# A change to a kernel

A Trainium2 kernel in Tile for eight cores. Each change is traced through the code before it is run; then its result is given, and at the end why.

## The inputs

From the reference program:

~~~python
D_MODEL = 1024
BATCH = 1
SEQ = 1024
DEPTH = 1
CHUNK = 64
Q_BLOCK = 128
SPARSE_Q_BLOCK = 64
D_MIX = D_MODEL
A_HEADS = 4
A_QK_DIM = 64
A_V_DIM = 2 * A_QK_DIM
A_WIDTH = A_HEADS * A_V_DIM
A_QK_WIDTH = A_HEADS * 2 * A_QK_DIM
B_HEADS = 8
B_HEAD_DIM = 64
B_WIDTH = B_HEADS * B_HEAD_DIM
IDX_HEADS = 4
IDX_DIM = 64
TOPK_MAX = 256
N_BUCKETS = 32
MAX_DISTANCE = 128
N_BIAS_HEADS = A_HEADS + B_HEADS
EPS = 1e-6
SPLIT_SIZES = (A_QK_WIDTH, A_QK_WIDTH, A_WIDTH, A_WIDTH,
               B_WIDTH, B_WIDTH, B_WIDTH, B_WIDTH,
               IDX_HEADS * IDX_DIM, IDX_DIM, IDX_HEADS)
D_IN_PROJ = sum(SPLIT_SIZES)
kernel_name = "hybrid_diffattn_dsa_streaming_block"
_drawn_inputs = setup_float32
def setup_float32(seed: int = 0) -> dict:
    key = jax.random.key(0)
    ks = jax.random.split(key, 12)
    f32 = jnp.float32
    x = jax.random.normal(ks[0], (BATCH, SEQ, D_MODEL), f32)
    norm_w = 1.0 + 0.01 * jax.random.normal(ks[1], (DEPTH, D_MODEL), f32)
    w_in = jax.random.normal(ks[2], (DEPTH, D_MODEL, D_IN_PROJ), f32) * D_MODEL ** -0.5
    w_out = jax.random.normal(ks[3], (DEPTH, D_MIX, D_MODEL), f32) * D_MIX ** -0.5
    lambda_q1 = 0.1 * jax.random.normal(ks[4], (DEPTH, A_QK_DIM), f32)
    lambda_k1 = 0.1 * jax.random.normal(ks[5], (DEPTH, A_QK_DIM), f32)
    lambda_q2 = 0.1 * jax.random.normal(ks[6], (DEPTH, A_QK_DIM), f32)
    lambda_k2 = 0.1 * jax.random.normal(ks[7], (DEPTH, A_QK_DIM), f32)
    subln_w = 1.0 + 0.01 * jax.random.normal(ks[8], (DEPTH, A_V_DIM), f32)
    rel_bias = 0.5 * jax.random.normal(ks[9], (N_BUCKETS, N_BIAS_HEADS), f32)
    final_norm_w = 1.0 + 0.01 * jax.random.normal(ks[10], (D_MODEL,), f32)
    return {"x": x, "norm_w": norm_w, "w_in": w_in, "w_out": w_out,
            "lambda_q1": lambda_q1, "lambda_k1": lambda_k1,
            "lambda_q2": lambda_q2, "lambda_k2": lambda_k2,
            "subln_w": subln_w, "rel_bias": rel_bias, "final_norm_w": final_norm_w}
def setup_float32(seed=0):
    import zlib
    import numpy as np
    out = dict(_drawn_inputs(seed))
    spreads = {}
    factors = {'norm_w': 6.452,
     'lambda_k1': 5.597,
     'lambda_q2': 5.953,
     'subln_w': 8.0,
     'final_norm_w': 5.843}
    for name, (base, spread) in spreads.items():
        noise = np.random.default_rng([zlib.crc32(name.encode()), seed]).standard_normal(out[name].shape)
        drawn = base * np.exp(spread * noise) if base else spread * noise
        out[name] = __import__('jax').numpy.asarray(drawn.astype(out[name].dtype))
    for name, factor in factors.items():
        out[name] = (out[name] * factor).astype(out[name].dtype)
    return out
def setup_inputs():
    return {k: jnp.asarray(v).astype(jnp.bfloat16) for k, v in setup_float32(0).items()}
~~~

## The kernel

This version passes the check below.

~~~python
import numpy as np
import ml_dtypes
import concourse.bass as bass
from concourse import mybir
F32 = mybir.dt.float32
F16 = mybir.dt.float16
BF = mybir.dt.bfloat16
ACT = mybir.ActivationFunctionType
ALU = mybir.AluOpType
AX = mybir.AxisListType
GROUPS = [list(range(8))]
BUCKET_STEPS = [(-90, 14), (-63, 13), (-45, 12), (-31, 11), (-22, 10), (-15, 9), (-11, 8), (-7, 7), (-6, 6),
                (-5, 5), (-4, 4), (-3, 3), (-2, 2), (-1, 1), (0, 0), (1, 17), (2, 18), (3, 19), (4, 20), (5, 21),
                (6, 22), (7, 23), (8, 24), (12, 25), (16, 26), (23, 27), (32, 28), (46, 29), (64, 30), (91, 31)]
NEG = -60000.0
OFF = dict(aq=0, ak=512, av=1024, ag=1536, bq=2048, bk=2560, bv=3072, bg=3584, idx=4096)
ROUNDS = 7
Z0 = 0.45
OUTER = 33.0
def input_shard_spec():
    return {}
def _bucket_onehot():
    rel = np.arange(-255, 129)
    b = np.full(rel.shape, 15)
    for start, v in BUCKET_STEPS:
        b[rel >= start] = v
    e = np.zeros((32, rel.size), np.float32)
    e[b, np.arange(rel.size)] += 1.0
    e[15, :] -= 1.0
    return e.astype(ml_dtypes.bfloat16)
def _norm_ppf(q):
    from statistics import NormalDist
    return NormalDist().inv_cdf(q)
def _row_table():
    tab = np.zeros((8, 128, 4), np.float32)
    for c in range(8):
        for p in range(128):
            ext = c * 128 + 64 + (64 if p >= 64 else 0)
            q = 1.0 - 256.0 / ext if ext > 256 else 0.02
            tab[c, p] = (ext, 1.0 / ext, _norm_ppf(min(max(q, 0.02), 0.98)) - Z0, 0.0)
    return tab
def kernel(tc, ins, outs):
    nc = tc.nc
    V, S, G, T, D = nc.vector, nc.scalar, nc.gpsimd, nc.tensor, nc.sync
    x, w_in, w_out = ins["x"], ins["w_in"], ins["w_out"]
    out = outs[0]
    eye = np.eye(128, dtype=np.float32)
    c_idf = nc.inline_tensor(eye, "c_idf")
    c_idb = nc.inline_tensor(eye.astype(ml_dtypes.bfloat16), "c_idb")
    c_idh = nc.inline_tensor(np.concatenate([eye, eye[::-1]], 1).astype(np.float16), "c_idh")
    c_oneh = nc.inline_tensor(_bucket_onehot(), "c_oneh")
    c_row = nc.inline_tensor(_row_table(), "c_row")
    c_iota = nc.inline_tensor(np.broadcast_to(np.arange(1024, dtype=np.float16), (128, 1024)).copy(), "c_iota")
    bias_dram = nc.dram_tensor("bias_scratch", [12, 384], F16)
    pid_s = nc.sync.partition_id()
    pid_g = nc.gpsimd.partition_id()
    xr = x[0].rearrange("(t p) d -> t p d", p=128)
    wv = w_in[0].rearrange("(k p) e -> p k e", p=128)
    with tc.sbuf_pool(name="per", bufs=1) as per, tc.sbuf_pool(name="wk", bufs=2) as wk, \
            tc.sbuf_pool(name="sm", bufs=4) as sm, \
            tc.psum_pool(name="ps", bufs=2) as ps, tc.psum_pool(name="pt", bufs=2) as pt, \
            tc.psum_pool(name="po", bufs=2) as po:
        def P(shape, dt, name, tag=None):
            return per.tile(shape, dt, name=name, tag=tag or name)
        idb = P([128, 128], BF, "idb")
        D.dma_start(out=idb[:], in_=c_idb[:, :])
        nw = P([128, 8], BF, "nw")
        D.dma_start(out=nw[:], in_=ins["norm_w"][0].rearrange("(k p) -> p k", p=128))
        wkw = P([128, 8, 68], BF, "wkw")
        D.dma_start(out=wkw[:], in_=wv[:, :, 4352:4420])
        xin = P([128, 8, 1024], BF, "xin", "g_xin")
        for t in range(4):
            D.dma_start(out=xin[:, t, :], in_=xr[t])
        wqi = P([128, 8, 256], BF, "wqi", "g_wqi")
        D.dma_start(out=wqi[:], in_=wv[:, :, 4096:4352])
        xown = P([128, 1024], BF, "xown")
        D.dma_start(out=xown[:], in_=x[0][bass.ds(pid_s * 128, 128), :])
        for t in range(4, 8):
            D.dma_start(out=xin[:, t, :], in_=xr[t])
        idf = P([128, 128], F32, "idf")
        D.dma_start(out=idf[:], in_=c_idf[:, :])
        rowt = P([128, 4], F32, "rowt")
        D.dma_start(out=rowt[:], in_=c_row[bass.ds(pid_s, 1), :, :].rearrange("o p f -> (o p) f"))
        iota = P([128, 1024], F16, "iota")
        D.dma_start(out=iota[:], in_=c_iota[:, :])
        oneh = P([32, 384], BF, "oneh")
        D.dma_start(out=oneh[:], in_=c_oneh[:, :])
        relb = P([32, 12], BF, "relb")
        D.dma_start(out=relb[:], in_=ins["rel_bias"][:, :])
        wraw = P([128, 8, 576], BF, "wraw", "g_wraw")
        for dst, n, off in ((0, 64, pid_s * 64 + OFF["bk"]), (64, 64, pid_s * 64 + OFF["ak"]),
                            (128, 64, pid_s * 64 + OFF["bq"]), (192, 64, pid_s * 64 + OFF["aq"]),
                            (256, 128, (pid_s // 2) * 128 + OFF["av"]), (384, 64, pid_s * 64 + OFF["bv"]),
                            (448, 64, pid_s * 64 + OFF["ag"]), (512, 64, pid_s * 64 + OFF["bg"])):
            D.dma_start(out=wraw[:, :, dst:dst + n], in_=wv[:, :, bass.ds(off, n)])
        idhx = P([128, 256], F16, "idhx")
        D.dma_start(out=idhx[:], in_=c_idh[:, :])
        idh, exh = idhx[:, 0:128], idhx[:, 128:256]
        lamt = P([128, 4, 64], BF, "lamt")
        for i, nme in enumerate(("lambda_q1", "lambda_k1", "lambda_q2", "lambda_k2")):
            D.dma_start(out=lamt[:, i, :], in_=ins[nme][0].partition_broadcast(128))
        subw = P([128, 128], BF, "subw")
        D.dma_start(out=subw[:], in_=ins["subln_w"][0].partition_broadcast(128))
        fnw = P([128, 1024], BF, "fnw")
        D.dma_start(out=fnw[:], in_=ins["final_norm_w"][:].partition_broadcast(128))
        ones = P([128, 128], F32, "ones")
        G.memset(ones[:], 1.0)
        mhalf = P([128, 8], F32, "mhalf")
        G.memset(mhalf[:], -0.5)
        half = P([128, 1], F32, "half")
        G.memset(half[:], 0.5)
        nwf = P([128, 8], F32, "nwf")
        V.tensor_copy(out=nwf[:], in_=nw[:])
        w32 = P([128, 8, 64], F32, "w32", "g_w32")
        wkhl = P([128, 8, 128], BF, "wkhl", "g_wk")
        V.tensor_tensor(out=w32[:], in0=wkw[:, :, 0:64], in1=nwf[:].unsqueeze(2).to_broadcast([128, 8, 64]), op=ALU.mult)
        V.tensor_copy(out=wkhl[:, :, 0:64], in_=w32[:])
        V.tensor_tensor(out=wkhl[:, :, 64:128], in0=w32[:], in1=wkhl[:, :, 0:64], op=ALU.subtract)
        xT = P([128, 8, 1024], BF, "xT", "g_xT")
        ssq = P([128, 8], F32, "ssq")
        rcol = P([128, 8], F32, "rcol")
        rbc = P([128, 1024], F32, "rbc")
        KA = P([128, 1024], F16, "KA", "g_KA")
        KB = P([128, 1024], F16, "KB", "g_KB")
        QA = P([128, 4, 128], F16, "QA")
        QB = P([128, 4, 128], F16, "QB")
        sc = P([128, 1024], F32, "sc")
        gcol = P([128, 1], F32, "gcol")
        iw = P([128, 4], F32, "iw")
        def transposes(src, dst):
            tp = pt.tile([128, 8, 128], BF, name="tp", tag="t")
            for k in range(8):
                T.transpose(tp[:, k, :], src[:, k * 128:(k + 1) * 128], idb[:])
            return tp
        def xtile(t):
            tp = transposes(xin[:, t, :], None)
            V.tensor_copy(out=xT[:, :, t * 128:(t + 1) * 128], in_=tp[:])
            junk = wk.tile([128, 1024], BF, name="junk")
            S.activation(out=junk[:], in_=xin[:, t, :], func=ACT.Square, accum_out=ssq[:, t:t + 1])
        kps = ps.tile([128, 1024], F32, name="s")
        def ik_mm(n):
            for k in range(8):
                T.matmul(kps[:, n * 512:(n + 1) * 512], lhsT=wkhl[:, k, :], rhs=xT[:, k, n * 512:(n + 1) * 512], start=(k == 0), stop=(k == 7))
        def ik_evac(n):
            sl = slice(n * 512, (n + 1) * 512)
            S.activation(out=KA[:, sl], in_=kps[:, sl], func=ACT.Copy, scale=gcol[:])
            S.activation(out=KB[0:64, sl], in_=kps[0:64, sl], func=ACT.Copy, scale=gcol[0:64])
            V.scalar_tensor_tensor(out=KB[64:128, sl], in0=kps[0:64, sl], scalar=gcol[0:64], in1=KA[0:64, sl], op0=ALU.mult, op1=ALU.subtract)
        def scores(n):
            sl = slice(n * 512, (n + 1) * 512)
            for h in range(4):
                lp = po.tile([128, 512], F32, name="o")
                T.matmul(lp[:], lhsT=QA[:, h, :], rhs=KA[:, sl], start=True, stop=False)
                T.matmul(lp[:], lhsT=QB[:, h, :], rhs=KB[:, sl], start=False, stop=True)
                rl = wk.tile([128, 512], F32, name="rl", bufs=3)
                S.activation(out=rl[:], in_=lp[:], func=ACT.Relu)
                if h == 0:
                    V.tensor_scalar(out=sc[:, sl], in0=rl[:], scalar1=iw[:, 0:1], scalar2=None, op0=ALU.mult)
                else:
                    V.scalar_tensor_tensor(out=sc[:, sl], in0=rl[:], scalar=iw[:, h:h + 1], in1=sc[:, sl], op0=ALU.mult, op1=ALU.add)
        for t in range(4):
            xtile(t)
        ik_mm(0)
        junk = wk.tile([128, 1024], BF, name="junk")
        ssqo = P([128, 1], F32, "ssqo")
        S.activation(out=junk[:], in_=xown[:], func=ACT.Square, accum_out=ssqo[:])
        gp = po.tile([128, 512], F32, name="o")
        T.matmul(gp[:, 0:1], lhsT=ones[:], rhs=ssqo[:], start=True, stop=True)
        gm = P([128, 1], F32, "gm")
        V.tensor_scalar(out=gm[:], in0=gp[:, 0:1], scalar1=1.0 / 131072, scalar2=1e-6, op0=ALU.mult, op1=ALU.add)
        G.tensor_tensor(out=gcol[:], in0=gm[:], in1=mhalf[:, 0:1], op=ALU.pow)
        tpo = transposes(xown[:], None)
        xs32 = P([128, 8, 128], F32, "xs32", "g_low")
        xsh = P([128, 8, 128], BF, "xsh", "g_xsh")
        xsl = P([128, 8, 128], BF, "xsl", "g_xsl")
        V.tensor_tensor(out=xs32[:], in0=tpo[:], in1=nwf[:].unsqueeze(2).to_broadcast([128, 8, 128]), op=ALU.mult)
        V.tensor_copy(out=xsh[:], in_=xs32[:])
        V.tensor_tensor(out=xsl[:], in0=xs32[:], in1=xsh[:], op=ALU.subtract)
        qps = po.tile([128, 512], F32, name="o")
        for pr_ in range(2):
            for g, xs in enumerate((xsh, xsl)):
                for k in range(8):
                    T.matmul(qps[:, pr_ * 128:(pr_ + 1) * 128], lhsT=wqi[:, k, pr_ * 128:(pr_ + 1) * 128], rhs=xs[:, k, :], start=(g == 0 and k == 0), stop=(g == 1 and k == 7))
        wps = po.tile([128, 512], F32, name="o")
        for g, xs in enumerate((xsh, xsl)):
            for k in range(8):
                T.matmul(wps[:, 0:4], lhsT=xs[:, k, :], rhs=wkw[:, k, 64:68], start=(g == 0 and k == 0), stop=(g == 1 and k == 7))
        for s_ in range(2):
            src = qps[s_ * 64:(s_ + 1) * 64, 0:256].rearrange("p (a f) -> p a f", a=2)
            for d in range(2):
                dst = QA[d * 64:(d + 1) * 64, s_::2, :]
                if d == 0:
                    V.tensor_scalar(out=dst, in0=src, scalar1=gcol[s_ * 64:(s_ + 1) * 64], scalar2=None, op0=ALU.mult)
                else:
                    S.activation(out=dst, in_=src, func=ACT.Copy, scale=gcol[s_ * 64:(s_ + 1) * 64])
            V.scalar_tensor_tensor(out=QB[0:64, s_::2, :], in0=src, scalar=gcol[s_ * 64:(s_ + 1) * 64], in1=QA[s_ * 64:(s_ + 1) * 64, s_::2, :], op0=ALU.mult, op1=ALU.subtract)
        G.tensor_copy(out=QB[64:128], in_=QA[64:128])
        V.tensor_copy(out=iw[:], in_=wps[:, 0:4])
        ik_evac(0)
        for t in range(4, 8):
            xtile(t)
        ik_mm(1)
        scores(0)
        ik_evac(1)
        scores(1)
        V.tensor_scalar(out=ssq[:], in0=ssq[:], scalar1=1.0 / 1024, scalar2=1e-6, op0=ALU.mult, op1=ALU.add)
        G.tensor_tensor(out=rcol[:], in0=ssq[:], in1=mhalf[:], op=ALU.pow)
        rhalf = P([128, 8], F32, "rhalf")
        G.tensor_scalar(out=rhalf[:], in0=rcol[:], scalar1=0.5, scalar2=0.0, op0=ALU.mult, op1=ALU.add)
        rps = ps.tile([128, 1024], F32, name="s")
        for t in range(8):
            T.matmul(rps[:, t * 128:(t + 1) * 128], lhsT=rcol[:, t:t + 1].to_broadcast([128, 128]), rhs=idf[:], start=True, stop=True)
        S.copy(out=rbc[:], in_=rps[:])
        alw = P([128, 1024], F32, "alw", "g_alw")
        V.tensor_scalar(out=alw[:], in0=iota[:], scalar1=rowt[:, 0:1], scalar2=None, op0=ALU.is_lt)
        pen = P([128, 1024], F32, "pen", "g_pen")
        G.tensor_scalar(out=pen[:], in0=alw[:], scalar1=-1.0, scalar2=1e30, op0=ALU.add, op1=ALU.mult)
        rbm = P([128, 1024], F32, "rbm", "g_rbm")
        G.tensor_tensor(out=rbm[:], in0=alw[:], in1=rbc[:], op=ALU.mult)
        s1, s2 = P([128, 1], F32, "s1"), P([128, 1], F32, "s2")
        V.scalar_tensor_tensor(out=sc[:], in0=sc[:], scalar=1.0, in1=rbm[:], op0=ALU.mult, op1=ALU.mult, accum_out=s1[:])
        junk = wk.tile([128, 1024], BF, name="junk")
        S.activation(out=junk[:], in_=sc[:], func=ACT.Square, accum_out=s2[:])
        V.tensor_tensor(out=sc[:], in0=sc[:], in1=pen[:], op=ALU.add)
        mu, sg_ = P([128, 1], F32, "mu"), P([128, 1], F32, "sg_")
        m2 = P([128, 1], F32, "m2")
        V.tensor_scalar(out=mu[:], in0=s1[:], scalar1=rowt[:, 1:2], scalar2=None, op0=ALU.mult)
        V.scalar_tensor_tensor(out=m2[:], in0=mu[:], scalar=mu[:], in1=mu[:], op0=ALU.mult, op1=ALU.bypass)
        V.scalar_tensor_tensor(out=sg_[:], in0=s2[:], scalar=rowt[:, 1:2], in1=m2[:], op0=ALU.mult, op1=ALU.subtract)
        V.tensor_scalar(out=sg_[:], in0=sg_[:], scalar1=1e-30, scalar2=None, op0=ALU.max)
        G.tensor_tensor(out=sg_[:], in0=sg_[:], in1=half[:], op=ALU.pow)
        lo, t1, nt2 = P([128, 1], F32, "lo"), P([128, 1], F32, "t1"), P([128, 1], F32, "nt2")
        w3 = P([128, 1], F32, "w3")
        b1, b2, c1, c2 = (P([128, 1], F32, n_) for n_ in ("b1", "b2", "c1", "c2"))
        cj = P([128, 1024], BF, "cj")
        V.scalar_tensor_tensor(out=t1[:], in0=sg_[:], scalar=rowt[:, 2:3], in1=mu[:], op0=ALU.mult, op1=ALU.add)
        V.scalar_tensor_tensor(out=nt2[:], in0=sg_[:], scalar=-2 * Z0, in1=t1[:], op0=ALU.mult, op1=ALU.subtract)
        V.scalar_tensor_tensor(out=lo[:], in0=sg_[:], scalar=-OUTER, in1=t1[:], op0=ALU.mult, op1=ALU.add)
        def probe():
            V.tensor_scalar(out=cj[:], in0=sc[:], scalar1=t1[:], scalar2=None, op0=ALU.is_ge, op1=ALU.add, accum_out=c1[:])
            jk = wk.tile([128, 1024], BF, name="junk")
            S.activation(out=jk[:], in_=sc[:], func=ACT.Sign, bias=nt2[:], accum_out=c2[:])
        probe()
        d_ = P([128, 1], F32, "d_")
        V.tensor_scalar(out=b1[:], in0=c1[:], scalar1=256.0, scalar2=None, op0=ALU.is_ge)
        V.tensor_scalar(out=b2[:], in0=c2[:], scalar1=-512.0, scalar2=None, op0=ALU.is_ge)
        V.tensor_tensor(out=d_[:], in0=b1[:], in1=b2[:], op=ALU.subtract)
        V.tensor_scalar(out=w3[:], in0=d_[:], scalar1=(2 * Z0 - OUTER) / 3, scalar2=OUTER / 3, op0=ALU.mult, op1=ALU.add)
        V.tensor_tensor(out=w3[:], in0=w3[:], in1=sg_[:], op=ALU.mult)
        V.tensor_scalar(out=b1[:], in0=b1[:], scalar1=OUTER, scalar2=None, op0=ALU.mult)
        V.scalar_tensor_tensor(out=b1[:], in0=b2[:], scalar=2 * Z0, in1=b1[:], op0=ALU.mult, op1=ALU.add)
        V.scalar_tensor_tensor(out=lo[:], in0=b1[:], scalar=sg_[:], in1=lo[:], op0=ALU.mult, op1=ALU.add)
        for r_ in range(ROUNDS):
            V.tensor_tensor(out=t1[:], in0=lo[:], in1=w3[:], op=ALU.add)
            V.scalar_tensor_tensor(out=nt2[:], in0=w3[:], scalar=-1.0, in1=t1[:], op0=ALU.mult, op1=ALU.subtract)
            probe()
            V.tensor_scalar(out=b1[:], in0=c1[:], scalar1=256.0, scalar2=w3[:], op0=ALU.is_ge, op1=ALU.mult)
            V.tensor_scalar(out=b2[:], in0=c2[:], scalar1=-512.0, scalar2=w3[:], op0=ALU.is_ge, op1=ALU.mult)
            V.scalar_tensor_tensor(out=lo[:], in0=b1[:], scalar=b2[:], in1=lo[:], op0=ALU.add, op1=ALU.add)
            if r_ < ROUNDS - 1:
                V.tensor_scalar(out=w3[:], in0=w3[:], scalar1=1.0 / 3, scalar2=None, op0=ALU.mult)
        hi, nhi = P([128, 1], F32, "hi"), P([128, 1], F32, "nhi")
        V.tensor_tensor(out=hi[:], in0=lo[:], in1=w3[:], op=ALU.add)
        V.tensor_scalar(out=nhi[:], in0=hi[:], scalar1=-1.0, scalar2=None, op0=ALU.mult)
        jk = wk.tile([128, 1024], BF, name="junk")
        chi = P([128, 1], F32, "chi")
        S.activation(out=jk[:], in_=sc[:], func=ACT.Sign, bias=nhi[:], accum_out=chi[:])
        low = P([128, 1024], F32, "low", "g_low")
        V.tensor_scalar(out=low[:], in0=sc[:], scalar1=hi[:], scalar2=-2e30, op0=ALU.is_ge, op1=ALU.mult)
        V.tensor_tensor(out=low[:], in0=low[:], in1=sc[:], op=ALU.add)
        m8 = P([128, 8], F32, "m8")
        V.max(out=m8[:], in_=low[:])
        need = P([128, 1], F32, "need")
        V.tensor_scalar(out=need[:], in0=chi[:], scalar1=-0.5, scalar2=-257.0, op0=ALU.mult, op1=ALU.add)
        V.tensor_scalar(out=need[:], in0=need[:], scalar1=7.0, scalar2=None, op0=ALU.min)
        sel8 = P([128, 8], F32, "sel8")
        thr = P([128, 1], F32, "thr")
        V.scalar_tensor_tensor(out=sel8[:], in0=iota[:, 0:8], scalar=need[:], in1=m8[:], op0=ALU.is_equal, op1=ALU.mult, accum_out=thr[:])
        V.tensor_scalar(out=thr[:], in0=thr[:], scalar1=-1e29, scalar2=None, op0=ALU.max)
        eq = P([128, 1024], F16, "eq", "g_xsh")
        V.tensor_scalar(out=eq[:], in0=sc[:], scalar1=thr[:], scalar2=None, op0=ALU.is_equal)
        nthr = P([128, 1], F32, "nthr")
        G.tensor_scalar(out=nthr[:], in0=thr[:], scalar1=-1.0, scalar2=0.0, op0=ALU.mult, op1=ALU.add)
        sgn = P([128, 1024], BF, "sgn", "g_KA")
        S.activation(out=sgn[:], in_=sc[:], func=ACT.Sign, bias=nthr[:])
        cgt = P([128, 1], F32, "cgt")
        V.tensor_scalar(out=sel8[:], in0=m8[:], scalar1=thr[:], scalar2=None, op0=ALU.is_gt, op1=ALU.add, accum_out=cgt[:])
        V.tensor_scalar(out=chi[:], in0=chi[:], scalar1=0.5, scalar2=512.0, op0=ALU.mult, op1=ALU.add)
        V.tensor_tensor(out=cgt[:], in0=cgt[:], in1=chi[:], op=ALU.add)
        run = P([128, 1024], F16, "run", "g_xsl")
        V.tensor_tensor_scan(out=run[:], data0=eq[:], data1=cj[:], initial=cgt[:], op0=ALU.add, op1=ALU.bypass)
        V.tensor_scalar(out=run[:], in0=run[:], scalar1=256.0, scalar2=None, op0=ALU.is_le)
        wsel = P([128, 1024], BF, "wsel", "g_KB")
        V.tensor_tensor(out=wsel[:], in0=run[:], in1=sgn[:], op=ALU.add)
        msk = P([128, 1024], BF, "msk")
        V.tensor_scalar(out=msk[:], in0=wsel[:], scalar1=1.0, scalar2=-NEG, op0=ALU.is_lt, op1=ALU.mult)
        wall = P([128, 8, 576], F16, "wall")
        for k in range(8):
            V.tensor_scalar(out=wall[:, k, :], in0=wraw[:, k, :], scalar1=nwf[:, k:k + 1], scalar2=None, op0=ALU.mult)
        wo = P([128, 8, 1024], BF, "wo", "g_xin")
        D.dma_start(out=wo[:], in_=w_out[0].rearrange("(k p) e -> p k e", p=128))
        qT, kT = P([128, 1024], F16, "qT"), P([128, 1024], F16, "kT")
        for dst, c0, sc_ in ((kT, 0, 1.0), (qT, 128, 0.125)):
            pp = ps.tile([128, 1024], F32, name="s")
            for n in range(2):
                for k in range(8):
                    T.matmul(pp[:, n * 512:(n + 1) * 512], lhsT=wall[:, k, c0:c0 + 128], rhs=xT[:, k, n * 512:(n + 1) * 512], start=(k == 0), stop=(k == 7))
            V.scalar_tensor_tensor(out=dst[:], in0=pp[:], scalar=sc_, in1=rbc[:], op0=ALU.mult, op1=ALU.mult)
        kAll = P([64, 8, 1024], F16, "kAll")
        qAll = P([64, 8, 128], F16, "qAll")
        with tc.collective(replica_groups=GROUPS, shared_outs=[kAll[:], qAll[:]], sems=2) as cc:
            ra, rb = cc.sems
            ia = cc.remote_dma_broadcast_einops(kAll[:], kT[0:64, :], remote_sem=ra, repeat="R p f -> S p R f")
            ib = cc.remote_dma_broadcast_einops(qAll[:], qT[0:64, :].rearrange("p (s f) -> p s f", s=8), remote_sem=rb, rearrange="R p S f -> S p R f")
            cc.wait_inc(ra, ia, acquire=[kAll[:]])
            cc.wait_inc(rb, ib, acquire=[qAll[:]])
        vv = P([128, 8, 128], F16, "vv")
        vB = P([128, 8, 64], F16, "vB")
        gg = P([128, 8, 128], F16, "gg")
        th = P([128, 8, 128], F16, "th")
        for t in range(8):
            pv = po.tile([128, 512], F32, name="o")
            for k in range(8):
                T.matmul(pv[:, 0:320], lhsT=xT[:, k, t * 128:(t + 1) * 128], rhs=wall[:, k, 256:576], start=(k == 0), stop=(k == 7))
            S.activation(out=vv[:, t, :], in_=pv[:, 0:128], func=ACT.Copy, scale=rcol[:, t:t + 1])
            S.activation(out=vB[:, t, :], in_=pv[:, 128:192], func=ACT.Copy, scale=rcol[:, t:t + 1])
            S.activation(out=gg[:, t, :], in_=pv[:, 192:320], func=ACT.Copy, scale=rcol[:, t:t + 1])
            S.activation(out=th[:, t, :], in_=pv[:, 192:320], func=ACT.Tanh, scale=rhalf[:, t:t + 1])
        vAll = P([128, 8, 512], F16, "vAll", "g_wraw")
        with tc.collective(replica_groups=GROUPS, shared_outs=[vAll[:]], sems=1) as cc:
            (ra,) = cc.sems
            ia = cc.remote_dma_broadcast_einops(vAll[:], vB[:].rearrange("p t f -> p (t f)"), remote_sem=ra, repeat="R p f -> S p R f")
            cc.wait_inc(ra, ia, acquire=[vAll[:]])
        sendA = P([128, 8, 256], F16, "sendA", "g_wqi")
        G.tensor_scalar(out=th[:], in0=th[:], scalar1=1.0, scalar2=0.5, op0=ALU.add, op1=ALU.mult)
        G.tensor_tensor(out=sendA[:, :, 128:256], in0=th[:], in1=gg[:], op=ALU.mult)
        pb = po.tile([128, 512], F32, name="o")
        T.matmul(pb[0:12, 0:384], lhsT=relb[:], rhs=oneh[:], start=True, stop=True)
        bsb = P([12, 384], F16, "bsb")
        S.copy(out=bsb[:], in_=pb[0:12, 0:384])
        D.dma_start(out=bias_dram[:, :], in_=bsb[:])
        hank = P([128, 256], F16, "hank")
        src = bias_dram[bass.ds(pid_s // 2, 1), :]
        D.dma_start(out=hank[:], in_=bass.AP(src.tensor, src.offset, [[1, 128], [1, 256]]))
        G.memset(hank[64:128, 192:256], NEG)
        toep = P([128, 8, 256], F16, "toep", "g_pen")
        bd = bias_dram[:, :]
        hankB = P([128, 8, 256], F16, "hankB", "g_low")
        D.dma_start(out=hankB[:], in_=bass.AP(bd.tensor, 4 * 384, [[1, 128], [384, 8], [1, 256]]))
        for u in range(2):
            sp = ps.tile([128, 1024], F32, name="s")
            for n in range(2):
                h0 = u * 4 + n * 2
                T.matmul(sp[:, n * 512:(n + 1) * 512], lhsT=exh, rhs=hankB[:, h0:h0 + 2, :], start=True, stop=True)
            S.copy(out=toep[:, u * 4:(u + 1) * 4, :], in_=sp[:].rearrange("p (a f) -> p a f", a=4))
        lpr = P([128, 2, 64], F32, "lpr")
        G.tensor_tensor(out=lpr[:], in0=lamt[:, 0::2, :], in1=lamt[:, 1::2, :], op=ALU.mult)
        lsum = P([128, 2], F32, "lsum")
        V.tensor_reduce(out=lsum[:], in_=lpr[:], axis=AX.X, op=ALU.add)
        lexp = P([128, 2], F32, "lexp")
        S.activation(out=lexp[:], in_=lsum[:], func=ACT.Exp)
        nlam = P([128, 1], F32, "nlam")
        V.tensor_scalar(out=nlam[:], in0=lexp[:, 1:2], scalar1=lexp[:, 0:1], scalar2=-0.2, op0=ALU.subtract, op1=ALU.add)
        sw = P([128, 128], F32, "sw")
        G.tensor_scalar(out=sw[:], in0=subw[:], scalar1=0.8, scalar2=0.0, op0=ALU.mult, op1=ALU.add)
        for i in range(8):
            w = (i + 1) * 128
            sp = ps.tile([128, 1024], F32, name="s")
            b0 = max(0, (i - 1) * 128)
            for c0 in range(0, w, 512):
                c1 = min(w, c0 + 512)
                a0, a1 = max(b0, c0), min(w, c1)
                T.matmul(sp[:, c0:c1], lhsT=qT[64:128, i * 128:(i + 1) * 128], rhs=kT[64:128, c0:c1], start=True, stop=a1 <= a0)
                if a1 > a0:
                    h0 = a0 - (i - 1) * 128
                    T.matmul(sp[:, a0:a1], lhsT=exh, rhs=hank[:, h0:h0 + a1 - a0], start=False, stop=True)
            nm = sm.tile([128, 1], F32, name="nm")
            V.tensor_reduce(out=nm[:], in_=sp[:, 0:w], axis=AX.X, op=ALU.max, negate=True)
            pr = wk.tile([128, 1024], F16, name="pr")
            su = sm.tile([128, 1], F32, name="su")
            S.activation(out=pr[:, 0:w], in_=sp[:, 0:w], func=ACT.Exp, bias=nm[:], accum_out=su[:])
            rs = sm.tile([128, 1], F32, name="rs")
            V.reciprocal(out=rs[:], in_=su[:])
            tp = pt.tile([128, 8, 128], F16, name="tp", tag="t")
            for j in range(i + 1):
                T.transpose(tp[:, j, :], pr[:, j * 128:(j + 1) * 128], idh)
            pT = wk.tile([128, 8, 128], F16, name="pT")
            S.copy(out=pT[:, 0:i + 1, :], in_=tp[:, 0:i + 1, :])
            op = po.tile([128, 512], F32, name="o")
            for j in range(i + 1):
                T.matmul(op[:, 0:128], lhsT=pT[:, j, :], rhs=vv[:, j, :], start=(j == 0), stop=(j == i))
            S.activation(out=sendA[:, i, 0:128], in_=op[:, 0:128], func=ACT.Copy, scale=rs[:])
        recvA = P([128, 8, 256], F16, "recvA", "g_rbm")
        with tc.collective(replica_groups=GROUPS, shared_outs=[recvA[:]], sems=1) as cc:
            (ra,) = cc.sems
            ia = cc.remote_dma_broadcast_einops(recvA[:], sendA[:], remote_sem=ra, rearrange="R p S f -> S p R f")
            cc.wait_inc(ra, ia, acquire=[recvA[:]])
        sneg = P([128, 8, 1152], F32, "sneg")
        G.memset(sneg[:, :, 0:128], 0.0)
        for h in range(8):
            sp = ps.tile([128, 1024], F32, name="s")
            for n in range(2):
                T.matmul(sp[:, n * 512:(n + 1) * 512], lhsT=qAll[:, h, :], rhs=kAll[:, h, n * 512:(n + 1) * 512], start=True, stop=True)
            S.activation(out=sneg[:, h, 128:1152], in_=sp[:], func=ACT.Copy, scale=-1.0)
            win = sneg[:, h, bass.ds(pid_g * 128, 256)]
            G.tensor_tensor(out=win, in0=win, in1=toep[:, h, :], op=ALU.subtract)
        ad = P([128, 4, 128], F32, "ad", "g_KA")
        V.scalar_tensor_tensor(out=ad[:], in0=recvA[:, 1::2, 0:128], scalar=nlam[:], in1=recvA[:, 0::2, 0:128], op0=ALU.mult, op1=ALU.add)
        asq = P([128, 4, 128], F32, "asq", "g_KB")
        G.tensor_tensor(out=asq[:], in0=ad[:], in1=ad[:], op=ALU.mult)
        ams = P([128, 4], F32, "ams")
        V.tensor_reduce(out=ams[:], in_=asq[:], axis=AX.X, op=ALU.add)
        V.tensor_scalar(out=ams[:], in0=ams[:], scalar1=1.0 / 128, scalar2=1e-6, op0=ALU.mult, op1=ALU.add)
        G.tensor_tensor(out=ams[:], in0=ams[:], in1=mhalf[:, 0:4], op=ALU.pow)
        gs = P([128, 4, 128], F32, "gs", "g_w32")
        for h in range(4):
            G.tensor_tensor(out=gs[:, h, :].rearrange("p (a b) -> p a b", a=2), in0=recvA[:, 2 * h:2 * h + 2, 128:192],
                            in1=sw[:].rearrange("p (a b) -> p a b", a=2), op=ALU.mult)
        mixA = P([128, 4, 128], F16, "mixA")
        for h in range(4):
            V.scalar_tensor_tensor(out=mixA[:, h, :], in0=ad[:, h, :], scalar=ams[:, h:h + 1], in1=gs[:, h, :], op0=ALU.mult, op1=ALU.mult)
        tpm = pt.tile([128, 8, 128], F16, name="tp", tag="t")
        for h in range(4):
            T.transpose(tpm[:, h, :], mixA[:, h, :], idh)
        mT = P([128, 8, 128], F16, "mT", "g_wk")
        S.copy(out=mT[:, 0:4, :], in_=tpm[:, 0:4, :])
        yp = ps.tile([128, 1024], F32, name="s")
        for n in range(2):
            for k in range(4):
                T.matmul(yp[:, n * 512:(n + 1) * 512], lhsT=mT[:, k, :], rhs=wo[:, k, n * 512:(n + 1) * 512], start=(k == 0), stop=False)
        mixB = P([128, 8, 64], F16, "mixB")
        for h in range(8):
            sw_ = sneg[:, h, 128:1152]
            nm = sm.tile([128, 1], F32, name="nm")
            V.tensor_tensor_reduce(out=sw_, in0=sw_, in1=msk[:], scale=1.0, scalar=3.0e38, op0=ALU.add, op1=ALU.min, accum_out=nm[:])
            pr = wk.tile([128, 1024], F16, name="pr")
            su = sm.tile([128, 1], F32, name="su")
            S.activation(out=pr[:], in_=sw_, func=ACT.Exp, bias=nm[:], scale=-1.0, accum_out=su[:])
            rs = sm.tile([128, 1], F32, name="rs")
            V.reciprocal(out=rs[:], in_=su[:])
            tp = pt.tile([128, 8, 128], F16, name="tp", tag="t")
            for j in range(8):
                T.transpose(tp[:, j, :], pr[:, j * 128:(j + 1) * 128], idh)
            pT = wk.tile([128, 8, 128], F16, name="pT")
            (V.tensor_copy if h % 2 else S.copy)(out=pT[:], in_=tp[:])
            op = po.tile([128, 512], F32, name="o")
            for j in range(8):
                T.matmul(op[:, 0:64], lhsT=pT[:, j, :], rhs=vAll[:, h, j * 64:(j + 1) * 64], start=(j == 0), stop=(j == 7))
            V.scalar_tensor_tensor(out=mixB[:, h, :], in0=op[:, 0:64], scalar=rs[:], in1=recvA[:, h, 192:256], op0=ALU.mult, op1=ALU.mult)
        tpm2 = pt.tile([128, 8, 128], F16, name="tp", tag="t")
        for h in range(4):
            T.transpose(tpm2[:, h, :], mixB[:, 2 * h:2 * h + 2, :].rearrange("p a b -> p (a b)"), idh)
        S.copy(out=mT[:, 4:8, :], in_=tpm2[:, 0:4, :])
        for n in range(2):
            for k in range(4, 8):
                T.matmul(yp[:, n * 512:(n + 1) * 512], lhsT=mT[:, k, :], rhs=wo[:, k, n * 512:(n + 1) * 512], start=False, stop=(k == 7))
        y = P([128, 1024], F32, "y", "g_alw")
        V.tensor_tensor(out=y[:], in0=yp[:], in1=xown[:], op=ALU.add)
        junk = wk.tile([128, 1024], BF, name="junk")
        yss = P([128, 1], F32, "yss")
        S.activation(out=junk[:], in_=y[:], func=ACT.Square, accum_out=yss[:])
        V.tensor_scalar(out=yss[:], in0=yss[:], scalar1=1.0 / 1024, scalar2=1e-6, op0=ALU.mult, op1=ALU.add)
        G.tensor_tensor(out=yss[:], in0=yss[:], in1=mhalf[:, 0:1], op=ALU.pow)
        yo = P([128, 1024], BF, "yo", "g_xsh")
        V.scalar_tensor_tensor(out=yo[:], in0=y[:], scalar=yss[:], in1=fnw[:], op0=ALU.mult, op1=ALU.mult)
        fin = P([128, 8, 1024], BF, "fin", "g_xT")
        with tc.collective(replica_groups=GROUPS, shared_outs=[fin[:]], sems=1) as cc:
            (ra,) = cc.sems
            ia = cc.remote_dma_broadcast_einops(fin[:], yo[:], remote_sem=ra, repeat="R p f -> S p R f")
            cc.wait_inc(ra, ia, acquire=[fin[:]])
        D.dma_start(out=out[0].rearrange("(r p) d -> p r d", p=128), in_=fin[:])
~~~

## The check

Each version is built for the chip and then run in the instruction-level simulator with its race detector on. The run must end, and the outputs must be finite and agree with the reference within bounds. A version can fail by a data race, a semaphore race, a deadlock, NaN or inf, wrong values, a read of memory that it has not written, or a refusal by the build. The simulator fills memory that was never written with NaN and refuses most reads of bytes that still belong to an earlier tile. Tile gives a tile its slot at its first write; tiles of one tag take their slots in the order in which the code first writes them, while other ready work may be reordered; a deadlock over slots is found when the kernel is built.

## Change 1, to the kernel above

~~~diff
--- before.py
+++ after.py
@@ -2,6 +2,8 @@
 import ml_dtypes
 import concourse.bass as bass
 from concourse import mybir
+from concourse.libnrt import PhysicalAddress
+from concourse.replica_groups import get_dma_mask_from_physical, logical_to_physical_core_id
 F32 = mybir.dt.float32
 F16 = mybir.dt.float16
 BF = mybir.dt.bfloat16
@@ -466,6 +468,16 @@
         fin = P([128, 8, 1024], BF, "fin", "g_xT")
         with tc.collective(replica_groups=GROUPS, shared_outs=[fin[:]], sems=1) as cc:
             (ra,) = cc.sems
-            ia = cc.remote_dma_broadcast_einops(fin[:], yo[:], remote_sem=ra, repeat="R p f -> S p R f")
-            cc.wait_inc(ra, ia, acquire=[fin[:]])
-        D.dma_start(out=out[0].rearrange("(r p) d -> p r d", p=128), in_=fin[:])
+            for arm in tc.SwitchCoreId([mybir.EngineType.Pool]):
+                rank = arm.logical % 8
+                node = arm.pa.node_id
+                cores = [logical_to_physical_core_id(arm.logical - rank + r, node) for r in range(8)]
+                masks = [get_dma_mask_from_physical(cores[r], cores[0]) for r in range(8)]
+                if rank:
+                    root = PhysicalAddress.from_phys(cores[0], node_id=node)
+                    cc.remote_dma(fin[:, rank, :], yo[:], remote_sem=ra, pid=root.pnc, routing_id=root.rid, dma_engine_mask=masks[rank])
+                else:
+                    cc.wait_entry_barrier(synchronizes=[fin[:]])
+                    cc.wait_inc(ra, sum(m.bit_count() for m in masks[1:]), acquire=[fin[:]])
+        D.dma_start(out=out[0, 0:128, :], in_=yo[:])
+        D.dma_start(out=out[0, 128:1024, :].rearrange("(r p) d -> p r d", p=128), in_=fin[:, 1:8, :])
~~~

### Trace

1. The hunks, in order.
 - The imports add `PhysicalAddress`, `get_dma_mask_from_physical` and `logical_to_physical_core_id`. No memory is touched.
 - The final collective keeps `fin` (tag `g_xT`), `yo` (tag `g_xsh`) and one semaphore `ra`. The broadcast becomes a per-core switch on the Pool engine.
 - Ranks 1 to 7 issue one `cc.remote_dma` into `fin[:, rank, :]`. Rank 0 issues `wait_entry_barrier` and one `wait_inc`.
 - The last store becomes two: rows 0 to 127 of `out[0]` from `yo`, and rows 128 to 1023 from `fin[:, 1:8, :]`. Both stand outside the switch.

2. Shapes. `fin` is `[128, 8, 1024]` BF, so 8 × 1024 × 2 = 16384 bytes per partition. `xT` has the same shape, dtype and tag, so the slot does not grow. `yo` is `[128, 1024]` BF, as is `fin[:, rank, :]`, so every send has equal sides. No space question arises.

3. Store shapes. `out[0, 128:1024, :]` has 896 rows, and `(r p) d` with p=128 gives r=7. Its source `fin[:, 1:8, :]` is `[128, 7, 1024]`, and the permuted DRAM view is `p r d`. These match. Together with rows 0 to 127 the stores cover 1024 rows once each. The SBUF side takes its partitions from dim 0, as the Trainium skill's SBUF page requires.

4. Trips of the switch.
 - With logical 0: `rank` = 0, `cores` covers logical 0 to 7, and the else arm runs.
 - With logical 3: `arm.logical - rank + r` again runs 0 to 7, the target is `cores[0]`, and the destination is `fin[:, 3, :]`.
 - With logical 7: the destination is `fin[:, 7, :]`.
 The seven destinations are disjoint and lie in core 0's SBUF only. Slot 0 of `fin` is written on no core, and the second store does not read slot 0. That hole is closed by `out=out[0, 0:128, :], in_=yo[:]`.

5. Do the increments on `ra` match the wait? Rank r sends with `dma_engine_mask=masks[rank]`, and the root waits for `sum(m.bit_count() for m in masks[1:])`. If each engine in a mask posts one increment, the seven sends give exactly that sum. The Trainium skill's DMA page describes each participating engine's last descriptor as a strongly ordered +1 that lands after that engine's data. The total is reached only when all seven transfers have posted everything, because nothing else in the printed lines adds to `ra`. A partial set cannot meet a wait for the full sum. How `remote_dma` counts internally is not printed, but the lines are consistent with that reading.

6. Can a sender overwrite core 0's slot while core 0 still uses `xT`? The last readers of `xT` are the projection matmuls, among them `lhsT=xT[:, k, t * 128:(t + 1) * 128]`. The later exchanges of `vAll` and `recvA` need core 0's results, and `vB` on core 0 comes after those matmuls. Every core's `yo` depends on `recvA`, which includes core 0's `sendA`, and this depends on core 0's `gg` and `th`, read from PSUM after the same matmuls. So any sender's `yo` is downstream of core 0's last `xT` read. `shared_outs=[fin[:]]` adds to that. No race shows here.

7. Can the root hang? Ranks 1 to 7 do not wait for a reply in the printed lines, and the root waits at its entry barrier and for their sends. `wait_entry_barrier` stands only in the root arm, while the sending arms carry a `remote_dma` of the same collective. Whether that call consumes the ready signals itself is not shown. Nothing printed makes a cycle.

8. Is the store on the root ordered behind the arrivals? `wait_inc` carries `acquire=[fin[:]]`, and the SP store reads `fin[:, 1:8, :]`. The acquire marks the write on which Tile orders the store across engines. Core 0 therefore stores arrived data, with `yo` of rank 0 in rows 0 to 127, which are the right rows.

9. Now the same two stores on ranks 1 to 7. They are not under `if rank`, so all eight cores run `D.dma_start(out=out[0, 128:1024, :]..., in_=fin[:, 1:8, :])`. Who writes `fin` on core 3? In the old code `repeat="R p f -> S p R f"` sent every block to every core. In the new code each `remote_dma` has `pid=root.pnc`, so nothing is addressed to core 3. No local instruction writes `fin` either: `fin[:, rank, :]` in the sending arm names bytes in the root's SBUF, not in the sender's. The arm has no `wait_inc` and no acquire.

10. What lies in those bytes on core 3? The slot is that of tag `g_xT`, whose earlier tile `xT` was written by `V.tensor_copy(out=xT[:, :, t * 128:(t + 1) * 128], in_=tp[:])` for all eight t. The 7 × 2048 = 14336 bytes per partition that the store reads still hold that earlier tile, under a name that nothing on this core has filled. The check refuses such a read. If the remote write is recorded locally for Tile's slot tracking, that covers the build, not the bytes on cores 1 to 7.

11. Would the values matter even without the refusal? On core 3, rows 0 to 127 of `out` receive the rows of rank 3, and rows 128 onward receive transposed input. That output is plainly not the reference on those cores. It is harmless only if core 0's output alone is compared and the other cores' reads go unpoliced. Which cores' outputs are compared is not printed.

12. Weighing. The semaphore count, the reuse of the slot on the root and the store shapes hold up on the printed lines. The fault met first is the read of `fin[:, 1:8, :]` on ranks 1 to 7, certain on every schedule because no write to `fin` is directed there. Wrong values on those cores would come after it. The forecast is a refused read of bytes that still hold `xT`. The main doubt is whether the simulator applies that rule on the non-root cores and whether only the root's output counts.

Verdict before the run: it reads memory that it has not written, or goes out of bounds (chance of passing: 36 in 100).

### Result

The version read memory that it had not written, or went out of bounds.

~~~text
concourse.bass_interp.WorkerFailure: Worker process crashed during simulation: 2 (exit code 1), 3 (exit code 1)
Worker 2 raised RuntimeError: Attempt to read data for sbuf tensor fin_1322 (id: 219) accessed memory that's potentially conflicting with
- xT_178 (line 66, id: 28)
(The other workers' errors are in this exception's `raised`, and on stderr.)
~~~

## Trying a fix

Steps 9 and 10 found it: workers 2 and 3 read `fin_1322` (id 219) over `xT_178` (line 66, id 28), because the second store runs outside `if rank`. Both stores belong in the root arm; the first puts a wrong block in rows 0 to 127 elsewhere.

~~~diff
--- before.py
+++ after.py
@@ -480,4 +480,4 @@
                     cc.wait_entry_barrier(synchronizes=[fin[:]])
                     cc.wait_inc(ra, sum(m.bit_count() for m in masks[1:]), acquire=[fin[:]])
-        D.dma_start(out=out[0, 0:128, :], in_=yo[:])
-        D.dma_start(out=out[0, 128:1024, :].rearrange("(r p) d -> p r d", p=128), in_=fin[:, 1:8, :])
+                    G.dma_start(out=out[0, 0:128, :], in_=yo[:])
+                    G.dma_start(out=out[0, 128:1024, :].rearrange("(r p) d -> p r d", p=128), in_=fin[:, 1:8, :])
~~~

Only the root now reads `fin[:, 1:8, :]`, and that read waits for its arm's count on `ra`. The stores go through Pool because the switch names only that engine. New risks are a count the first fault hid, an ordinary DMA refused inside the collective's arm, and a comparison that also covers ranks 1 to 7, whose `out` is now unwritten. The last would defeat any root-only gather, so a pass is likelier than not. Chance of passing: 66 in 100.

The patched version passed the check.

The patched version passes, though it was not run on a chip. The patch cures the fault: ranks 1 to 7 no longer read `fin`, and the gather stays. It gives up the SP queue for both stores and any output on those ranks. Moving the `yo` store was not tested alone. "workers 2 and 3 read `fin_1322`" says too much: both crashed, but the printed read is worker 2's.

## Why change 1 failed

The deciding rule is the check's: most reads of bytes that still belong to an earlier tile are refused, this store's among them, on ranks 1 to 7. With `bufs=1` tiles of one tag share a slot, and a write sent to the root's SBUF fills nothing in the sender's. Before the change, `repeat="R p f -> S p R f"` filled `fin` on every core and `cc.wait_inc(ra, ia, acquire=[fin[:]])` ordered the store behind it, so the store could stand outside any switch.

The trace in hindsight. Steps 9 and 10 decided it, and both hold. Step 12's doubt whether the rule is applied on non-root cores is settled by worker 2's message. Its other doubt is settled for this check: the patched version stores on rank 0 alone and passes, so the output of ranks 1 to 7 is not needed.

Step 9's "The arm has no `wait_inc` and no acquire" is true of the sending arm. A declared count that is awaited after the join would not fill those bytes either.

Step 5 rested on a reading of how `remote_dma` counts, step 7 on ready signals that are not printed. The patched version keeps those lines and passes.

To carry over. When an all-to-all push becomes a gather to one root, check that every later read of bytes that only the root receives stands in the root's arm. On the other cores, unless they write those bytes themselves, the slot's bytes still hold an earlier tile, or nothing written if there was none.
